# A change to a kernel

A Trainium2 kernel in raw Bass. Each change is traced through the code before it is run; then its result is given, and at the end why.

## The inputs

From the reference program:

~~~python
D_MODEL = 1024
BATCH = 1
SEQ = 1024
DEPTH = 1
CTX_LEN = 256
GRID_W = 64
MIX_WIDTH = D_MODEL
HY_WIDTH = MIX_WIDTH // 2
HG_WIDTH = MIX_WIDTH - HY_WIDTH
HG_HEADS = 4
HG_HEAD_DIM = HG_WIDTH // HG_HEADS
HY_ORDER = 2
HY_SHORT = 3
HY_BANDS = 16
HY_POS_DIM = 2 * HY_BANDS + 1
HY_FILTER_HIDDEN = 64
HY_DECAY_TARGET = 1e-2
HY_FAST_DECAY = 0.3
HY_SLOW_DECAY = 1.5
HY_WINDOW_SHIFT = 0.05
CHUNK = 64
N_EXPERTS = 16
CAPACITY_FACTOR = 2
EXPERT_FF = 2 * D_MODEL
IN_COLS = 3 * HY_WIDTH + 5 * HG_WIDTH
EPS = 1e-6
DEPTH_2 = 2
MIX_W = D_MODEL
FOURIER_W = MIX_W // 4
FOURIER_GROUPS = 4
FOURIER_GD = FOURIER_W // FOURIER_GROUPS
POOL_W = MIX_W // 4
POOL_WINDOWS = (2, 4, 8, 16)
POOL_GD = POOL_W // len(POOL_WINDOWS)
ATTN_W = MIX_W - FOURIER_W - POOL_W
QK_DIM = 64
V_DIM = 2 * QK_DIM
N_HEADS = ATTN_W // V_DIM
QK_W = N_HEADS * 2 * QK_DIM
Q_BLOCK = 128
ROPE_THETA = 10000.0
A_OFF = 0
B_OFF = A_OFF + FOURIER_W
Q_OFF = B_OFF + POOL_W
K_OFF = Q_OFF + QK_W
def setup_inputs(seed=0):
    out = dict(first_inputs(seed))
    for name, value in second_inputs(seed + 1).items():
        if name != "x":
            out[name + "_2"] = value
    return out
def setup_inputs(seed=0):
    import zlib
    import numpy as np
    out = dict(_drawn_inputs(seed))
    spreads = {}
    factors = {'ctx': 8.0,
     'c_ctx': 8.0,
     'hy_conv_b': 5.138,
     'hy_pos_b1': 3.801,
     'hy_freq1': 8.0,
     'hy_pos_b2': 3.218,
     'hy_freq2': 8.0,
     'hy_norm_g': 5.101,
     'hg_lb': 5.534,
     'hg_norm_g': 7.145,
     'norm2_g': 4.88,
     'ctx_2': 2.706,
     'norm_g_2': 4.217,
     'qk_norm_g_2': 8.0,
     'lam_vecs_2': 8.0,
     'subln_g_2': 7.177}
    for name, (base, spread) in spreads.items():
        noise = np.random.default_rng([zlib.crc32(name.encode()), seed]).standard_normal(out[name].shape)
        drawn = base * np.exp(spread * noise) if base else spread * noise
        out[name] = jnp.asarray(drawn.astype(out[name].dtype))
    for name, factor in factors.items():
        out[name] = (out[name] * factor).astype(out[name].dtype)
    return out
~~~

## The kernel

This version passes the check below. Parts that the changes do not touch are left out, as marked.

~~~python
import math
from contextlib import ExitStack, contextmanager
import concourse.bass as bass
import numpy as np
from concourse import mybir
F32 = mybir.dt.float32
F32R = mybir.dt.float32r
BF16 = mybir.dt.bfloat16
U32 = mybir.dt.uint32
ALU = mybir.AluOpType
ACT = mybir.ActivationFunctionType
AX = mybir.AxisListType.X
P = 128
D = 1024
KD = D // P
SEQ = 1024
# ... lines 17 to 21 left out
GRID = 64
# ... lines 23 to 41 left out
        self.sem, self.n = sem, 0
# ... lines 43 to 48 left out
        self.sem, self.base = sem, 0
    def at(self, k):
        return self.base + 16 * k
    def close(self, k):
        self.base += 16 * k
class Core:
# ... lines 55 to 58 left out
        self.dve = Chain(self.sem("dve_step_done"))
        self.act = Chain(self.sem("act_step_done"))
        self.pool = Chain(self.sem("pool_step_done"))
        self.load = [Lane(self.sem(f"load_done_{i}")) for i in range(12)]
# ... lines 63 to 66 left out
    def stored(self, eng, lanes):
        for lane in lanes:
            eng.wait_ge(lane.sem, lane.at(0))
# ... lines 70 to 76 left out
        self.core, self.nc, self.name = core, core.nc, name
# ... lines 78 to 82 left out
    def sb(self, name, shape, dt=F32):
        return self.stack.enter_context(self.nc.sbuf_tensor(f"{self.name}_{name}", shape, dt))
# ... lines 85 to 88 left out
        core = self.core
# ... lines 90 to 97 left out
        core = self.core
        mine, core.used_sems = core.used_sems, []
# ... lines 100 to 143 left out
        raw = [st.sb(f"raw{i}", [P, KD, BANK]) for i in range(RING)]
# ... lines 145 to 271 left out
        self.core, self.nc = core, core.nc
        self.jobs = [("col", g) for g in self.COLS] + [("row", g) for g in self.ROWS] + [("late", i) for i in range(LATE_EARLY)]
        self.N, self.NC, self.NR = len(self.jobs), len(self.COLS), len(self.ROWS)
        self.raw = [st.sb(f"vec{i}", [P, KD // 2, BANK]) for i in range(self.SLOTS)]
# ... lines 276 to 300 left out
        for to, g in self.bias_of:
# ... lines 302 to 349 left out
        core, c0 = self.core, 4 * self.COLS[0]
# ... lines 351 to 385 left out
    def close(self):
        for r in range(2):
            self.kept[r].close((self.N - self.NC) // 2)
# ... lines 389 to 391 left out
        self.core, self.nc = core, core.nc
# ... lines 393 to 430 left out
class LateMods:
    RING, ROWS, N = 3, 4, len(LATE)
    def __init__(self, core, st):
        self.core, self.nc = core, core.nc
        self.raw = [st.sb(f"raw{i}", [P, KD, BANK]) for i in range(self.RING)]
# ... lines 436 to 438 left out
        self.lane, self.kept = core.load[9:9 + self.RING], core.hstore[0:self.ROWS]
    def load(self, sp, j):
        if j >= self.RING:
            sp.wait_ge(self.done, j - self.RING + 1)
        sp.dma_start(self.raw[j % self.RING][:, :, :], late_weights(self.core, LATE_EARLY + j, 0, KD)
                     ).then_inc(self.lane[j % self.RING].sem, 16)
    def products(self, pe, j, k0=0, k1=KD):
        if k0 == 0:
            if j >= 2:
                pe.wait_ge(self.copied, j - 1)
            pe.wait_ge(self.lane[j % self.RING].sem, self.lane[j % self.RING].at(j // self.RING + 1))
# ... lines 450 to 465 left out
    def close(self):
        for r in range(self.RING):
            self.lane[r].close(len(range(r, self.N - LATE_EARLY, self.RING)))
        for r in range(self.ROWS):
            self.kept[r].close(len(range(r, self.N - LATE_EARLY, self.ROWS)))
def stage_front(core, name, segs, order, groups, rope=None, space=None, late=None, given=None, follow=False, mod=None,
# ... lines 472 to 498 left out
    with Stage(core, name) as st:
# ... lines 500 to 557 left out
        def x_loaded(eng, t):
            lane, count = x_lane(t)
            eng.wait_ge(lane.sem, lane.at(count))
# ... lines 561 to 571 left out
        with st.block() as block:
# ... lines 573 to 701 left out
            def _(act):
# ... lines 703 to 719 left out
                def modulate(t):
# ... lines 721 to 724 left out
                    for k in range(4):
                        last = nc.scalar.activation(whole[t % 2][:, k, :], bank[4 + 2 * (t % 2)][:, k * P:(k + 1) * P],
                                                    ACT.Identity, bias=sh[:, k:k + 1], scale=sc[:, k:k + 1])
# ... lines 728 to 987 left out
                        for j in range(sums.NC, sums.NC + sums.NR):
                            if i == sums.last_job(j) + 1:
                                sums.add_bias(dve, j)
                    a, b = rope_at(i - 1), rope_at(i - 2)
                    if a is not None:
                        total(a)
                    if b is not None:
                        rotate(b)
                    if 0 <= i < N and i == final[jobs[i][0]] and jobs[i][0] + 1 < G:
                        for k in range(KD):
                            split_low(jobs[i][0] + 1, k)
        for j in range(RX):
            core.load[j].close(len(range(j, n, RX)) - (1 if ahead and j < 2 else 0))
        for j in range(2 if ahead else 0):
            core.load[8 + j].close(1)
        if late is not None:
            core.load[10].close(3)
        for j in range(KP):
            core.load[RX + j].close(G)
        if vectors:
            sums.close()
        for j in range(RS):
            core.hstore[j].close(len(range(j, len(plain), RS)))
        for j in range(2 if R else 0):
            core.hstore[RS + j].close(stores_of(j, R))
        if space:
            for j in range(2):
                core.store[j].close(NT // 2)
HY_RAW, HY_EARLY = 2, 3
class HyenaStart:
    def __init__(self, core):
        win, wave, w_in, skip = core.filter_in
        rest = win[:, :, :].rearrange("p j c -> p (j c)")
        self.raw = [rest[:, i * SEQ:(i + 1) * SEQ] for i in range(HY_RAW)]
        self.fold = [[rest[:, HY_RAW * SEQ + (2 * i + s) * (SEQ // 2):HY_RAW * SEQ + (2 * i + s + 1) * (SEQ // 2)]
# ... lines 1023 to 1034 stand in the diff
    step(nc.vector.scalar_tensor_tensor(m[:, :, 1:GRID], r[:, :, 0:GRID - 1], w[0], m[:, :, 1:GRID], ALU.mult, ALU.add))
    return nc.vector.scalar_tensor_tensor(m[:, :, 0:GRID - 1], r[:, :, 1:GRID], w[2], m[:, :, 0:GRID - 1], ALU.mult, ALU.add)
def hyena_fold(core, n, tile, natural):
    half = SEQ // 2
    add, sub = core.hyena_start.fold[n % 2]
    lo, hi = tile[:, 1:half], tile[:, SEQ - 1:half:-1] if natural else tile[:, half + 1:SEQ]
    core.nc.gpsimd.tensor_copy(add[:, 0:1], tile[:, half:half + 1])
    core.nc.gpsimd.tensor_copy(sub[:, 0:1], tile[:, 0:1])
    core.nc.gpsimd.tensor_tensor(add[:, 1:half], lo, hi, ALU.add)
    return core.nc.gpsimd.tensor_tensor(sub[:, 1:half], lo, hi, ALU.subtract)
def stage_filter(core, name="filter"):
    nc, io = core.nc, core.io
    HF = NT // 2
    RS = 6
    with Stage(core, name) as st:
        st.sb("inputs", [P, KD * BANK + 4 * D])
        win, wave, w_in, skip = core.filter_in
        tab = [st.sb("cos", [P, NT, SEQ // 2]), st.sb("sin", [P, NT, SEQ // 2])]
        wave_high, hs = st.sb("wave_high", [P, SEQ], F32R), st.sb("hs", [P, SEQ], F32R)
        w_fold = st.sb("w_fold", [P, 2, 2, HY])
        w_high, w_low = (st.sb(k, [P, 2, 2, HY], F32R) for k in ("w_high", "w_low"))
        lag0 = st.sb("lag0", [P, 2])
        fold = [[st.sb(f"sum{o}", [P, NT, HY]), st.sb(f"dif{o}", [P, NT, HY])] for o in range(2)]
        whole, first = [st.sb(f"abs{i}", [P, 2, HY]) for i in range(2)], [st.sb(f"first{i}", [P, HY]) for i in range(2)]
        acc = [st.sb(f"acc{o}", [P, HY]) for o in range(2)]
        eo = [[st.sb(f"{c}{i}", [P, HY]) for i in range(2)] for c in ("even", "odd")]
        gain = [st.sb(f"gain{o}", [P, HY]) for o in range(2)]
        ones = st.sb("ones", [P, P])
        out = [st.sb(f"out{i}", [P, HY]) for i in range(RS)]
        bank = st.banks(8)
        windows, tables, high, split, wfold, whigh, wsplit, taps, windowed, summed, normed, gains, spec, scaled, \
            final, ones_set, absd = (st.sem(k) for k in (
                "windows", "tables", "wave_high", "wave_split", "w_fold", "w_high", "w_split", "taps",
                "windowed", "summed", "normed", "gains", "spec", "scaled", "final", "ones", "abs"))
        core.hyena_start = start = HyenaStart(core)
        conv_done = st.sem("conv")
        pairs = [(o, f, s) for o in range(2) for f in range(HF) for s in range(2)]
        NPAIR = len(pairs) // 2
        with st.block() as block:
            @block.sync
            def _(sp):
# ... lines 1076 to 1079 left out
                for i, (o, f, s) in enumerate(pairs):
                    if i == NPAIR + 1:
                        sp.wait_ge(windowed, 2 * NT)
                        sp.wait_ge(wsplit, 2)
                        for c in range(HY_RAW):
# ... lines 1085 to 1156 left out
            def _(pool):
                core.pool(pool, nc.gpsimd.memset(ones[:, :], 1.0))
                nc.gpsimd.memset(w_low[HFF:P, :, :, :].bitcast(F32), 0.0).then_inc(ones_set, 1)
                for i, (o, f, s) in enumerate(pairs):
# ... lines 1161 to 1168 left out
                    if i in (NPAIR + 5, NPAIR + 6):
                        c = i - NPAIR - 5
                        pool.wait_ge(conv_done, c + 1)
                        hyena_fold(core, c, start.mix[c], True)
            @block.vector
            def _(dve):
# ... lines 1175 to 1249 left out
                for i in range(NPAIR, 2 * NPAIR):
                    scale(i)
                    c = {NPAIR + 2: 0, NPAIR + 3: 1, NPAIR + 6: 2}.get(i)
                    if c is not None:
                        lane = core.load[c % HY_RAW]
                        dve.wait_ge(lane.sem, lane.at(c // HY_RAW + 1))
                        short_conv(core, step, c, start.mix[c]).then_inc(conv_done, 1)
        for j in range(RS):
            core.hstore[j].close(len(range(j, 2 * len(pairs), RS)))
        for j in range(HY_RAW):
            core.load[j].close(len(range(j, HY_EARLY, HY_RAW)))
        core.load[8].close(2)
        core.load[9].close(4)
        core.load[10].close(2)
        core.load[11].close(1)
class HgrnHead:
    def __init__(self, region):
        TL = NT + NC_
        at = [0]
        def take(n):
            at[0] += n
            return region[:, at[0] - n:at[0]]
        tiles = lambda ap: ap.rearrange("p (t c) -> p t c", c=P)
        self.z = [take(TL * P) for d in range(2)]
        self.f = [tiles(z) for z in self.z]
        self.gates = tiles(take(TL * P))
        self.x_flat = take(2 * TL * P)
        self.x = [tiles(self.x_flat[:, d * TL * P:(d + 1) * TL * P]) for d in range(2)]
        self.carry = tiles(take(TL * P))
        self.kx_flat = take(2 * TL * P)
        self.kx = [tiles(self.kx_flat[:, d * TL * P:(d + 1) * TL * P]) for d in range(2)]
        self.k1 = tiles(take(NT * P))
        self.ksum = tiles(take(NT * P))
        self.q = take(NT * P)
        self.kh_flat = [take(TL * P) for d in range(2)]
        self.kh = [tiles(k) for k in self.kh_flat]
        self.whole1, self.last1 = take(TL), take(TL)
        self.dec = [take(TL) for d in range(2)]
        self.rest = region[:, at[0]:]
def stage_hyena(core, name="hyena"):
# ... lines 1290 to 1300 stand in the diff
        def take(n):
            at[0] += n
            return forward[:, at[0] - n:at[0]]
        fwd = [take(4 * TH).rearrange("p (j k) -> p j k", k=TH) for s in range(2)]
        spec = [take(4 * HY).rearrange("p (q c) -> p q c", c=HY) for f in range(RSP)]
        u = [take(4 * HY).rearrange("p (j c) -> p j c", c=HY) for s in range(2)]
        wide = [take(4 * HY) for f in range(2)]
        head = core.hgrn_head = HgrnHead(forward)
        inv = [st.sb("inv_add", [P, FT, TH]), st.sb("inv_sub", [P, FT, TH])]
        fs = start.fold
        G = [st.sb("p", [P, 2 * FT + 1, HY]), st.sb("q", [P, 2 * FT + 1, HY])]
        term = [[st.sb(f"term{i}{j}", [P, HY]) for j in range(4)] for i in range(2)]
        copied = start.spare
        sm, df = term[0][0], term[0][1]
        ones = st.sb("ones", [P, P])
        bank = st.banks(8)
        hg_gates, hg_f, hg_q, hg_log_f, hg_log_k, hg_x, hg_kx, hg_carried, zeroed = (st.sem(k) for k in (
            "hg_sigmoid", "hg_f", "hg_q", "hg_log_f", "hg_log_k", "hg_x", "hg_kx", "hg_carried", "zeroed"))
        (table, lohi, folded, last_folded, turned, u_ready, odd_done, spectrum, half_copied, parted, released, p_ready, q_ready,
         p_summed, p_paired, q_paired, q_last, back, b_copied, used, sided, y_done, squared, ssq, ones_set) = (
             st.sem(k) for k in (
                 "table", "lohi", "folded", "last_folded", "turned", "u_ready", "odd_done", "spectrum", "half_copied", "parted",
                 "released", "p_ready", "q_ready", "p_summed", "p_paired", "q_paired", "q_last", "back", "b_copied",
                 "used", "sided", "y_done", "squared", "ssq", "ones"))
# ... lines 1325 to 1331 stand in the diff
        def unit(n):
            o, i = divmod(n, UN)
            f, s = divmod(i, 2)
            b = ring[o][i % 3]
            return o, f, s, bank[b], bank[b + 1]
        def result(n):
            o, c = divmod(n, CH)
            b = (ring[o][2], ring[o][0], ring[o][1], turning[o])[c]
            return bank[b], bank[b + 1]
        def spectrum_rows(o, s, f):
            return core.spectra[o, s].rearrange("(m f p) c -> f p m c", m=2, p=P)[f]
        def sides(i):
            return [wide[i % 2][:, r * SEQ:(r + 1) * SEQ].rearrange("p (r c) -> p r c", c=GRID) for r in range(2)]
        with st.block() as block:
            @block.sync
            def _(sp):
                tables = {4: ("t_fwd_sub", fwd[1], fwd_table[1]), 6: ("t_inv_add", inv[0], table), 7: ("t_inv_sub", inv[1], table)}
                load_hyena_raw(core, sp, HY_EARLY)
                sp.dma_start(fwd[0], io["t_fwd_add"].rearrange("(j p) k -> p j k", p=P)).then_inc(fwd_table[0], 16)
                for i in range(HY_EARLY + 1, 3 * CH):
                    if i in tables:
                        src, dst, loaded = tables[i]
                        sp.dma_start(dst if i == 4 else dst[:, :, :], io[src].rearrange("(j p) k -> p j k", p=P)
                                     ).then_inc(loaded, 16)
                    if i - RAW >= HY_EARLY:
                        sp.wait_ge(used, i - RAW - HY_EARLY + 1)
                    load_hyena_raw(core, sp, i)
                sp.wait_ge(spectrum, 2 * UN)
                for d in range(2):
                    row = (16 + 4 * d) * P
                    sp.dma_start(head.z[d], core.proj_t[row:row + P, :]).then_inc(core.load[8 + d].sem, 16)
                sp.wait_ge(used, 3 * CH - HY_EARLY)
                sp.dma_start(head.q, core.proj_t[12 * P:13 * P, 0:SEQ]).then_inc(core.load[10].sem, 16)
            @block.gpsimd
            def _(pool):
                core.stored(pool, core.hstore[0:6])
                nc.gpsimd.memset(ones[:, :], 1.0).then_inc(ones_set, 1)
                for o in range(2):
                    for c in range(CH):
# ... lines 1371 to 1373 left out
                        if n >= HY_EARLY:
                            pool.wait_ge(lohi, n + 1 - HY_EARLY)
                        pool.wait_ge(turned, 2 * (n - 1))
                        hyena_fold(core, n, mix[c], o == 0).then_inc(folded, 1)
                    for f in range(FT):
                        F, Q = o * FT + f, o * (FT - 1) + f
# ... lines 1380 to 1389 left out
                        if f == FT - 1:
# ... lines 1391 to 1401 left out
            def _(act):
# ... lines 1403 to 1417 left out
                    act.wait_ge(hg_x, 1)
                    act.wait_ge(zeroed, 2)
                    nc.scalar.activation(head.last1, head.f[1][:, :, P - 1], ACT.Ln)
                    nc.scalar.activation(head.gates[:, :, 0:1], head.carry[:, :, 0:1], ACT.Copy)
                    nc.scalar.activation(head.gates[:, :, 1:P], head.f[1][:, :, 0:P - 1], ACT.Ln).then_inc(hg_log_f, 1)
                def head_carried(act):
                    act.wait_ge(hg_kx, 2)
                    act.wait_ge(hg_x, 2)
                    nc.scalar.activation(head.dec[0], head.x[0][:, :, P - 1], ACT.Exp)
                    nc.scalar.activation(head.kh[0], head.kh[0], ACT.Exp)
                    nc.scalar.activation(head.dec[1], head.whole1, ACT.Exp, scale=-1.0)
                    nc.scalar.activation(head.kh[1], head.kx[1], ACT.Exp).then_inc(hg_carried, 1)
                def place_u(m):
                    c = m % CH
                    for s in range(2):
                        act.wait_ge(turned, 2 * m + s + 1)
                        nc.scalar.activation(u[s][:, :, c * P:(c + 1) * P],
                                             bank[turning[m // CH] + s][:, :].rearrange("p (j c) -> p j c", c=P),
                                             ACT.Copy).then_inc(u_ready, 1)
                def load_spectrum(F):
                    o, f = divmod(F, FT)
                    if F >= RSP:
                        act.wait_ge(q_ready, F - RSP + 1)
                    for s in range(2):
                        act.dma_start(spec[F % RSP][:, 2 * s:2 * s + 2, :], spectrum_rows(o, s, f)
                                      ).then_inc(core.load[4 + F % RSP].sem, 16)
                def copy_half(n):
                    o, f, s, even, odd = unit(n)
                    act.wait_ge(odd_done, n + 1)
                    if n >= 2:
                        act.wait_ge(parted, n - 1)
                    nc.scalar.activation(copied[n % 2], odd[:, :], ACT.Copy).then_inc(half_copied, 1)
                def side_term(i, r):
                    w0, b0 = AT_A["hy_conv_w"], AT_A["hy_conv_b"]
                    if r == 0:
                        lane, count = raw_lane(i)
# ... lines 1454 to 1463 stand in the diff
                    if r == 2:
                        last.then_inc(sided, 1)
                def side_terms(i):
                    for r in range(3):
                        side_term(i, r)
                def copy_result(n):
                    o, c = divmod(n, CH)
                    act.wait_ge(back, n + 1)
                    act.wait_ge(parted, UN * (o + 1))
                    if c >= 2:
                        act.wait_ge(y_done if o else lohi, c - 1 if o else CH - HY_EARLY + c - 1)
                    nc.scalar.activation(copied[n % 2], result(n)[1][:, :], ACT.Copy).then_inc(b_copied, 1)
                def square(c):
                    act.wait_ge(y_done, c + 1)
                    core.act(act, nc.scalar.activation(mix[CH + c][:, :], mix[2 * CH + c][:, :], ACT.Square))
                    nc.scalar.activation(mix[c][:, :], mix[2 * CH + c][:, :], ACT.Copy,
                                         scale=core.col_a[:, AT_A["hy_norm_g"] + c:AT_A["hy_norm_g"] + c + 1]
# ... lines 1481 to 1488 stand in the diff
                        place_u(1)
                        core.stored(act, core.hstore[0:6])
                        for F in range(RSP):
                            load_spectrum(F)
                        place_u(2)
                        place_u(3)
                    for f in range(FT):
                        for s in range(2):
                            if o and f == 0:
                                act.wait_ge(lohi, CH - HY_EARLY + CH - 1 + s)
                            copy_half(UN * o + 2 * f + s)
                            for i, r in SIDES.get((o, 2 * f + s), []):
                                side_term(i, r)
                        if f and FT * o + f + 1 < 2 * FT:
                            load_spectrum(FT * o + f + 1)
                    if o == 0:
                        load_spectrum(FT + 1)
                        copy_result(0)
                        side_terms(8)
                        copy_result(1)
# ... lines 1509 to 1518 stand in the diff
                        copy_result(CH)
                        head_forward_logs(act)
                        copy_result(CH + 1)
                        square(0)
                        head_backward_logs(act)
                        copy_result(CH + 2)
                        square(1)
                        copy_result(CH + 3)
                        square(2)
                        square(3)
                        head_carried(act)
                for c in range(CH):
                    act.wait_ge(core.hstore[c].sem, core.hstore[c].at(1))
            @block.tensor
            def _(pe):
                def turn(n):
                    if n == 2 * CH - 1:
                        pe.wait_ge(last_folded, 1)
                    elif n >= 2:
                        pe.wait_ge(folded, n - 1)
                    if n == CH:
                        pe.wait_ge(lohi, CH - HY_EARLY + 1)
                    for s in range(2):
                        if 2 * n + s >= 2:
                            pe.wait_ge(u_ready, 2 * n + s - 1)
                        for j in range(4):
                            at = j // 2 + 2 * P * (j % 2)
                            last = nc.tensor.transpose(bank[turning[n // CH] + s][:, j * P:(j + 1) * P],
                                                       fs[n % 2][s][:, at:at + 2 * P - 1:2], core.ident[:, :])
                        last.then_inc(turned, 1)
                def forward(n, c0, c1):
                    o, f, s, even, odd = unit(n)
                    i, w = n % UN, slice(c0 * P, c1 * P)
                    if i >= 3:
                        pe.wait_ge(released, n - 2)
                    elif o:
                        pe.wait_ge(lohi, CH - HY_EARLY + i + 2)
                    pe.wait_ge(u_ready, 2 * (CH * o + c1))
                    if n < 2:
                        pe.wait_ge(fwd_table[s], 16)
                    for half, to in ((1, odd), (0, even)):
                        more = half == 0 and s == 0
                        for k in range(2):
                            j = 2 * half + k
                            last = nc.tensor.matmul(to[:, w], fwd[s][:, j, f * P:(f + 1) * P], u[s][:, j, w],
                                                    start=(k == 0), stop=(k == 1 and not more))
                        if more:
                            last = nc.tensor.matmul(to[:, w], ones[0:1, :], u[1][0:1, 0, w], start=False, stop=True)
                        if c1 == CH:
                            last.then_inc(spectrum if half == 0 else odd_done, 1)
                def back_term(n, f, r, h):
                    o, c = divmod(n, CH)
                    a, b, e = slots(o, f)
                    return nc.tensor.matmul(result(n)[r][:, h * HB:(h + 1) * HB], G[r][:, b if h else e, c * P:(c + 1) * P],
                                            inv[r][:, f, h * HB:(h + 1) * HB], start=(f == 0), stop=(f == FT - 1))
                def edge(n, f):
                    o, c = divmod(n, CH)
                    nc.tensor.matmul(result(n)[1][:, 0:1], G[0][:, slots(o, f)[2], c * P:(c + 1) * P], ones[:, 0:1],
                                     start=False, stop=False)
                def first_half(n, f):
                    o = n // CH
                    pe.wait_ge(p_paired, FT * o + f + 1)
                    back_term(n, f, 0, 0)
                    if f < FT - 1:
                        pe.wait_ge(q_paired, (FT - 1) * o + f + 1)
                    else:
                        pe.wait_ge(q_last, o + 1)
                        edge(n, f)
                    back_term(n, f, 1, 0)
                    if f < FT - 1:
                        edge(n, f)
                def second_half(n):
                    for r in range(2):
                        for f in range(FT):
# ... lines 1593 to 1602 stand in the diff
                            pe.wait_ge(released, UN * o + 8)
                            for f in range(FT - 1):
                                first_half(n, f)
                        first_half(n, FT - 1)
                        second_half(n)
                        if o == 0 and c == 2:
                            turn(CH)
                def square_sums(c):
                    pe.wait_ge(squared, c + 1)
                    for t in range(NT):
                        last = nc.tensor.matmul(bank[0][:, NT * c + t:NT * c + t + 1], mix[CH + c][:, t * P:(t + 1) * P],
                                                ones[:, 0:1], start=True, stop=True)
                    return last
                for c in range(3):
                    turn(c)
                pe.wait_ge(ones_set, 1)
                for o in range(2):
                    forward(o * UN, 0, 3)
                    turn(o * CH + 3)
                    forward(o * UN, 3, CH)
                    for i in range(1, UN):
                        forward(o * UN + i, 0, CH)
                    if o == 0:
                        pe.wait_ge(table, 32)
                    inverse(o)
                    if o == 0:
                        turn(CH + 1)
                        turn(CH + 2)
                for c in range(CH):
                    last = square_sums(c)
                last.then_inc(ssq, 1)
            @block.vector
            def _(dve):
                step = lambda ins: core.dve(dve, ins)
                def conv(i):
                    lane, count = raw_lane(i)
                    dve.wait_ge(lane.sem, lane.at(count))
                    short_conv(core, step, i, mix[i]).then_inc(used, 1)
                    dve.wait_ge(used, i - HY_EARLY + 1)
                def conv_with_sides(i):
                    m = mix[i].rearrange("p (r c) -> p r c", c=GRID)
                    before, behind = sides(i)
                    dve.wait_ge(sided, i - HELPED[0] + 1)
                    step(nc.vector.tensor_tensor(m[:, :, 1:GRID], before[:, :, 0:GRID - 1], m[:, :, 1:GRID], ALU.add))
                    nc.vector.tensor_tensor(m[:, :, 0:GRID - 1], behind[:, :, 1:GRID], m[:, :, 0:GRID - 1], ALU.add
                                            ).then_inc(used, 1)
                    dve.wait_ge(used, i - HY_EARLY + 1)
# ... lines 1650 to 1657 left out
                def sum_products(o, f):
                    n, F = UN * o + 2 * f, o * FT + f
                    a, b, e = slots(o, f)
                    lane, t = core.load[4 + F % RSP], term[F % 2]
                    c_, c1_, d_, d1_ = (spec[F % RSP][:, i, :] for i in range(4))
                    u_, v1_ = part(n)
                    dve.wait_ge(lane.sem, lane.at(2 * (F // RSP + 1)))
# ... lines 1665 to 1669 left out
                    nc.vector.tensor_tensor(t[3][:, :], v1_, d1_, ALU.mult).then_inc(released, 1)
                def difference_products(o, f):
                    n, F = UN * o + 2 * f + 1, o * FT + f
                    a, b, e = slots(o, f)
                    t = term[F % 2]
                    c_, c1_, d_, d1_ = (spec[F % RSP][:, i, :] for i in range(4))
# ... lines 1676 to 1680 left out
                    last = f == FT - 1
# ... lines 1682 to 1686 left out
                    if last:
                        dve.wait_ge(q_paired, (FT - 1) * (o + 1))
# ... lines 1689 to 1691 left out
                    dve.sem_inc(released, 1)
# ... lines 1693 to 1696 left out
                def finish(n):
                    o, c = divmod(n, CH)
                    a, b = result(n)[0], copied[n % 2]
                    x = mix[(o + 1) * CH + c]
                    to = x if o else mix[c]
# ... lines 1702 to 1715 left out
                    else:
                        dve.wait_ge(lohi, CH - HY_EARLY + c + 1)
                def head_keys():
                    for d in range(2):
                        dve.wait_ge(hg_gates, d + 1)
                        nc.vector.tensor_scalar(head.z[d], head.z[d], core.lb[:, 1, d * 4:d * 4 + 1], core.lb[:, 0, d * 4:d * 4 + 1],
                                                ALU.mult, ALU.add).then_inc(hg_f, 1)
                    dve.wait_ge(hg_f, 2)
                    step(nc.vector.tensor_scalar(head.k1, head.f[1][:, 0:NT, :], -1.0, 1.0, ALU.mult, ALU.add))
                    step(nc.vector.scalar_tensor_tensor(head.ksum, head.f[0][:, 0:NT, :], 1.0, head.k1, ALU.subtract, ALU.subtract))
                def head_sums(d):
                    flat = lambda ap: ap.rearrange("p t c -> p (t c)")
                    dve.wait_ge(hg_log_f, d + 1)
                    if d == 0:
                        dve.wait_ge(zeroed, 2)
                    scan = nc.vector.tensor_tensor_scan(flat(head.x[d]), flat(head.carry), flat(head.gates), 0.0,
                                                        ALU.mult, ALU.subtract if d else ALU.add)
                    if d:
                        step(scan)
                        scan = nc.vector.tensor_tensor(head.whole1, head.x[1][:, :, P - 1], head.last1, ALU.subtract)
                    scan.then_inc(hg_x, 1)
                    dve.wait_ge(hg_x, d + 1)
                    dve.wait_ge(hg_log_k, d + 1)
                    kx = nc.vector.scalar_tensor_tensor(head.kx[d], head.kx[d], -100.0, head.x[d], ALU.max, ALU.subtract)
                    if d:
                        kx.then_inc(hg_kx, 1)
                    else:
                        step(kx)
                        nc.vector.tensor_tensor(head.kh[0], head.x[0][:, :, P - 1:P].to_broadcast([P, NT + NC_, P]), head.kx[0],
                                                ALU.add).then_inc(hg_kx, 1)
                def last_fold():
                    n = 2 * CH - 1
                    half, tile = SEQ // 2, mix[CH - 1]
                    add, sub = fs[n % 2]
                    dve.wait_ge(turned, 2 * (n - 1))
                    nc.vector.tensor_copy(add[:, 0:1], tile[:, half:half + 1])
                    nc.vector.tensor_copy(sub[:, 0:1], tile[:, 0:1])
                    nc.vector.tensor_tensor(add[:, 1:half], tile[:, 1:half], tile[:, half + 1:SEQ], ALU.add)
                    nc.vector.tensor_tensor(sub[:, 1:half], tile[:, 1:half], tile[:, half + 1:SEQ], ALU.subtract
                                            ).then_inc(last_folded, 1)
# ... lines 1756 to 1782 stand in the diff
                finish(CH + 1)
                finish(CH + 2)
                finish(CH + 3)
                head_sums(1)
# ... lines 1787 to 1793 stand in the diff
            core.load[8 + j].close(1)
        for j in range(CH):
            core.hstore[j].close(1)
def stage_hgrn(core, name="hgrn"):
    nc, io = core.nc, core.io
    H, TL = HG_HEADS, NT + NC_
    ORDER = [[NT + c for c in range(NC_)] + list(range(NT)), [NT + c for c in reversed(range(NC_))] + list(reversed(range(NT)))]
    STEPS = TL - 1
    SB = 4
    NSB = -(-2 * STEPS // SB)
    RIDERS = {(0, 1): (None, 0), (1, 0): (0, 1), (1, 1): (1, 2), (2, 0): (2, 3), (2, 1): (3, 4), (3, 0): (4, None)}
    UT = NT // 2
    NP = 2 * LEVELS
    NB = 2
    with Stage(core, name) as st:
        v = st.sb("v", [P, TL, BANK])
        mask = st.sb("mask", [P, 4 * NB, P])
        S = [[st.sb(f"s{d}{i}", [P, NT, P]) for d in range(2)] for i in range(2)]
        R = [st.sb("r0", [P, NP, UT, P])]
        head = core.hgrn_head
        st.sb("head", [P, 8 * SEQ + 16 * HY])
        sides = lambda ap: ap.rearrange("p (d t c) -> p d t c", d=2, c=P)
        z, gates, carry = head.z, head.gates, head.carry
        X, KX = sides(head.x_flat), sides(head.kx_flat)
        k1, ksum, kh, whole1, last1 = head.k1, [head.ksum], head.kh, head.whole1, head.last1
        q_ = [head.q.rearrange("p (t c) -> p t c", c=P)]
        s0, ob = head.rest[:, 0:P], [head.rest[:, (1 + i) * P:(2 + i) * P] for i in range(2)]
        dec = [head.dec, [st.sb(f"dec{d}", [P, TL])[:, :] for d in range(2)]]
        ksum.append(st.sb("ksum1", [P, NT, P])[:, :, :])
        q_.append(st.sb("q1", [P, NT, P])[:, :, :])
        R.append(st.sb("r1", [P, NP, UT, P]))
        qh = [[st.sb(f"qh{d}{i}", [P, NT, P]) for d in range(2)] for i in range(2)]
        kt = [st.sb(f"kt{i}", [P, SB, P]) for i in range(2)]
        masked = [st.sb(f"masked{i}", [P, 4, P]) for i in range(4)]
        ob += [st.sb(f"ob{i}", [P, P])[:, :] for i in range(2, 4)]
        bank = st.banks(8)
# ... lines 1830 to 1835 left out
        core.out_first = dead[:, 0:BANK].rearrange("p (h c) -> p h c", c=P), dead[:, BANK:2 * BANK]
# ... lines 1837 to 1857 left out
        with st.block() as block:
            @block.sync
            def _(sp):
                def load_z(h):
                    for d in range(2):
# ... lines 1863 to 1866 left out
                        sp.dma_start(z[d][:, :], core.proj_t[row:row + P, :]).then_inc(core.load[d].sem, 16)
                def load_q(h):
# ... lines 1869 to 1872 left out
                    sp.dma_start(q_[h % 2][:, :, :], core.proj_t[row:row + P, 0:SEQ].rearrange("p (t c) -> p t c", c=P)
# ... lines 1874 to 1893 left out
            def _(act):
                def forget_gates(h, d):
# ... lines 1896 to 1901 left out
                    nc.scalar.activation(z[d][:, :], z[d][:, :], ACT.Identity, bias=core.lb[:, 0, c:c + 1],
# ... lines 1903 to 2242 left out
def stage_mix_norm(core, raw, yo, hT, logits, name="mixout"):
# ... lines 2244 to 2247 left out
    with Stage(core, name) as st:
# ... lines 2249 to 2270 left out
        with st.block() as block:
# ... lines 2272 to 2316 left out
            def _(act):
# ... lines 2318 to 2344 left out
                def modulate(t):
                    act.wait_ge(xturned, 2 * t + 1)
                    for k in range(4):
                        last = nc.scalar.activation(hT[:, k, t * P:(t + 1) * P], bank[5][:, k * P:(k + 1) * P],
                                                    ACT.Identity, bias=sh[:, k:k + 1], scale=sc[:, k:k + 1])
# ... lines 2350 to 2519 left out
def stage_router(core, scores, raw, late, name="router"):
# ... lines 2521 to 2632 left out
def stage_moe(core, raw, yo, follow, name="moe"):
    nc, io = core.nc, core.io
    RW, RP = len(raw), 3
    with Stage(core, name) as st:
# ... lines 2637 to 2650 left out
        core.last_scatter = last_scatter
# ... lines 2652 to 2657 left out
        with st.block() as block:
# ... lines 2659 to 2772 left out
            def _(act):
# ... lines 2774 to 2782 left out
                def modulate(e):
                    if e:
                        act.wait_ge(xplaced, 2 * e)
                    for half in range(2):
                        act.wait_ge(xturn, 2 * e + half + 1)
                        for k in range(4 * half, 4 * half + 4):
                            last = nc.scalar.activation(xw[:, k, :], bank[4 + half][:, (k % 4) * P:(k % 4 + 1) * P],
                                                        ACT.Identity, bias=sh[:, k:k + 1], scale=sc[:, k:k + 1])
# ... lines 2791 to 2868 left out
def stage_attend(core, l, tiles_q, y_att, ahead, name):
# ... lines 2870 to 2887 left out
    with Stage(core, name) as st:
# ... lines 2889 to 2902 left out
        with st.block() as block:
            @block.sync
            def _(sp):
                def load_head(h):
                    if h >= 2:
                        sp.wait_ge(scored, 2 * (h - 1) * nq)
                    for m in range(2):
                        lane = core.load[2 + 2 * (h % 2) + m]
                        for dst, src in ((q_parts, core.q_parts), (k_high, core.k_high), (k_low, core.k_low)):
                            sp.dma_start(dst[h % 2][:, m, :].bitcast(F32), src[2 * h + m, :, :]).then_inc(lane.sem, 16)
                core.stored(sp, core.hstore[0:8])
                sp.dma_start(lv[:, :, :], io["lam_vecs_2"][l].partition_broadcast(P)).then_inc(vectors, 16)
                for h in range(HEADS2):
# ... lines 2916 to 2922 left out
                    if h == 1:
                        for dst, src, lane in ahead:
                            sp.dma_start(dst, src).then_inc(core.load[lane].sem, 16)
            @block.tensor
            def _(pe):
                def score(i, m):
                    h, t, k0, k1 = items[i]
                    hb, tok = h % 2, slice(t * P, (t + 1) * P)
                    if i % nq == 0:
                        lane = core.load[2 + 2 * hb + m]
                        pe.wait_ge(lane.sem, lane.at(3 * (h // 2 + 1)))
# ... lines 2934 to 3021 left out
            def _(dve):
# ... lines 3023 to 3026 left out
                def mix(i):
# ... lines 3028 to 3042 left out
                for i in range(steps + 1):
# ... lines 3044 to 3056 left out
                    if 2 <= i <= N + 1:
                        mix(i - 2)
# ... lines 3059 to 3070 left out
def stage_mix2(core, l, segs, a, tab, y_att, y_mix, raw, name):
# ... lines 3072 to 3076 left out
    with Stage(core, name) as st:
        eo = [st.sb(f"eo{i}", [P, 2, BANK]) for i in range(2)]
        tabc = [st.sb(f"tabc{i}", [P, NC_, CTX]) for i in range(2)]
        F = [[st.sb(f"f{cs}{c}", [P, W]) for c in range(2)] for cs in range(2)]
# ... lines 3081 to 3433 left out
    core = Core(nc, io, tap)
    with core.stack:
        core.ident = core.keep("ident", [P, P])
        core.col_a, core.col_b = core.keep("col_a", [P, N_A]), core.keep("col_b", [P, N_B])
        core.col_c = core.keep("col_c", [HFF, 4])
        core.lb = core.keep("lb", [P, 2, 8])
        core.mod1 = core.keep("mod1", [P, 48, 2])
        core.mod2 = [core.keep(f"mod2_{l}", [P, 24, 2]) for l in range(2)]
        core.sc = [core.keep(f"sc{i}", [P, 8]) for i in range(7)]
        core.eps, core.silu = core.keep("eps", [P, 1]), core.keep("silu", [P, 32])
        core.hy_rms, core.hy_rstd = core.keep("hy_rms", [P, NT]), core.keep("hy_rstd", [P, NT])
        core.moe_idx, core.moe_gate = core.keep("moe_idx", [P, E], U32), core.keep("moe_gate", [P, E])
        core.mod_rows = [core.dram("mod_rows1", [2, 48 * P]), core.dram("mod_rows2", [2, 24 * P]),
                         core.dram("mod_rows3", [2, 24 * P])]
# ... lines 3448 to 3452 left out
    core.hy_wave = core.dram("hy_wave", [HFF, SEQ])
    with Stage(core, "first") as st:
        raw, x = st.sb("raw", [P, KD, BANK]), [st.sb(f"x{i}", [P, D]) for i in range(4)]
# ... lines 3456 to 3462 left out
def run_first_projection(core, given):
    io = core.io
    win, (wave, w0, w1, skips) = given
    core.filter_in = win, wave, [w[:, :].rearrange("p (s c) -> p s c", s=2) for w in (w0, w1)], [
        skips[:, o * HY:(o + 1) * HY] for o in range(2)]
# ... lines 3468 to 3477 left out
    core.proj_t = core.dram("proj_t", [24 * P, TOK])
    core.vg = core.dram("vg", [TOK, 2 * BANK])
# ... lines 3480 to 3485 left out
    for src, dst, ctx in ((0, 0, False), (1, 1, False), (2, 2, False), (3, 3, False), (5, 4, True), (6, 5, True)):
        js = []
        for s in range(4):
            row = (dst * 4 + s) * P
            for t0, n in ((0, 512), (512, 512)) + (((SEQ, CTX),) if ctx else ()):
                js.append(("ch", s, t0, n, core.proj_t[row:row + P, t0:t0 + n]))
# ... lines 3492 to 3496 left out
    core.spectra = core.dram("spectra", [2, 2, SEQ, HY])
    stage_filter(core)
def run_hyena(core, out):
    core.mix_t = core.dram("mix_t", [D, SEQ])
    stage_hyena(core)
def run_hgrn(core, out):
    core.hg_o = core.dram("hg_o", [SEQ, HG_HEADS * P])
    stage_hgrn(core)
def run_moe(core, out):
    core.x1 = core.dram("x1", [SEQ, D])
    core.xn2 = core.dram("xn2", [SEQ, D])
    core.scattered = core.sem("moe_scattered")
    core.shared = Stage(core, "shared")
    with Stage(core, "first_head") as sf:
        core.head_parts = [sf.sb(k, [P, 2, TOK], F32R) for k in ("q", "k_high", "k_low")]
        core.head_v = sf.sb("v", [P, NT + NC_, P])
    core.z = core.shared.sb("z", [P, ZN])
    with Stage(core, "moe_w") as sw:
        raw = [core.z[:, ZN - KD * BANK:ZN], core.z[:, 0:KD * BANK], sw.sb("raw2", [P, KD * BANK])]
# ... lines 3516 to 3540 left out
        self.raw = raw[0][:, :].rearrange("p (k n) -> p k n", n=BANK)
# ... lines 3542 to 3557 left out
def run_second_front(core, l, space=None, given=None, ahead=None, mod=None):
# ... lines 3559 to 3561 left out
        core.x2 = core.dram("x2", [SEQ, D])
        core.x3, core.ctx3 = core.dram("x3", [SEQ, D]), core.dram("ctx3", [CTX, D])
        core.a_tok, core.b_t = core.dram("a_tok", [TOK, 256]), core.dram("b_t", [256, TOK])
        core.v_tok = core.dram("v_tok", [TOK, BANK])
        core.q_parts, core.k_high, core.k_low = (core.dram(k, [2 * HEADS2, P, TOK]) for k in ("q_parts", "k_high", "k_low"))
        core.gate_t = core.dram("gate_t", [D, TOK])
# ... lines 3568 to 3594 left out
        run_second_front(core, l, given=(front_raw, [core.z[:, i * D:(i + 1) * D] for i in range(4)]), ahead=tile, mod=mod)
# ... lines 3596 to 3611 left out
        raw = [front_raw[:, 4 * i:4 * i + 4, :] for i in range(2)]
# ... lines 3613 to 3632 left out
def tables():
# ... lines 3634 to 3671 left out
    rows, cols = np.arange(SEQ) // GRID, np.arange(SEQ) % GRID
# ... lines 3673 to 3703 left out
~~~

## The check

Each version is built for the chip and then run in the instruction-level simulator with its race detector on. The run must end, and the outputs must be finite and agree with the reference within bounds. A version can fail by a data race, a semaphore race, a deadlock, NaN or inf, wrong values, a read of memory that it has not written, or a refusal by the build. The simulator fills memory that was never written with NaN and refuses most reads of bytes that still belong to an earlier tile.

## Change 1, to the kernel above

~~~diff
--- before.py
+++ after.py
@@ -1023,12 +1023,17 @@
                       for s in range(2)] for i in range(2)]
         self.mix = [wave[:, :]] + [w[:, :, :].rearrange("p s c -> p (s c)") for w in w_in]
         self.spare = skip
+        self.extra = None
+def hyena_raw(core, i):
+    start = core.hyena_start
+    j = i % HY_RAW if i < HY_EARLY else (1, 0, 2)[(i - HY_EARLY) % 3]
+    return (start.raw[0], start.raw[1], start.extra)[j], core.load[j]
 def load_hyena_raw(core, sp, i):
-    sp.dma_start(core.hyena_start.raw[i % HY_RAW], core.proj_t[i * P:(i + 1) * P, 0:SEQ]
-                 ).then_inc(core.load[i % HY_RAW].sem, 16)
+    raw, lane = hyena_raw(core, i)
+    sp.dma_start(raw, core.proj_t[i * P:(i + 1) * P, 0:SEQ]).then_inc(lane.sem, 16)
 def short_conv(core, step, i, to):
     w0, b0 = AT_A["hy_conv_w"], AT_A["hy_conv_b"]
-    nc, raw = core.nc, core.hyena_start.raw[i % HY_RAW]
+    nc, raw = core.nc, hyena_raw(core, i)[0]
     w = [core.col_a[:, w0 + 12 * j + i:w0 + 12 * j + i + 1] for j in range(3)]
     r, m = raw.rearrange("p (r c) -> p r c", c=GRID), to.rearrange("p (r c) -> p r c", c=GRID)
     step(nc.vector.tensor_scalar(to, raw, w[1], core.col_a[:, b0 + i:b0 + i + 1], ALU.mult, ALU.add))
@@ -1290,11 +1295,12 @@
     nc, io = core.nc, core.io
     CH, TH = HY // P, SEQ // 2
     HB, FT, UN = BANK // 2, TH // P, 2 * TH // P
-    RAW, RSP = HY_RAW, 2
+    RAW, RSP = 3, 2
     HELPED = range(CH + 2, 3 * CH)
     with Stage(core, name) as st:
         start = core.hyena_start
         st.sb("started", [P, KD * BANK + 4 * D])
+        start.extra = st.sb("raw2", [P, SEQ])[:, :]
         mix = start.mix + [st.sb(f"mix{i}", [P, SEQ])[:, :] for i in range(HY_EARLY, 3 * CH)]
         forward = st.sb("forward", [P, 8 * SEQ + 16 * HY])
         at = [0]
@@ -1325,7 +1331,7 @@
         fwd_table = [st.sem("table_add"), st.sem("table_sub")]
         ring, turning = [(2, 4, 6), (2, 4, 0)], (0, 6)
         def raw_lane(i):
-            return core.load[i % RAW], i // RAW + 1 - len(range(i % RAW, HY_EARLY, RAW))
+            return hyena_raw(core, i)[1], (i - HY_EARLY) // RAW + 1
         def slots(o, f):
             a = [[0, 1, 2, 3, 8], [8, 0, 1, 2, 3]][o]
             return a[f], 4 + f, a[4] if f == 0 else a[f - 1]
@@ -1454,10 +1460,10 @@
                         act.wait_ge(lane.sem, lane.at(count))
                         if i - 2 in HELPED:
                             act.wait_ge(used, i - 2 - HY_EARLY + 1)
-                        nc.scalar.activation(mix[i], core.hyena_start.raw[i % RAW], ACT.Identity,
+                        nc.scalar.activation(mix[i], hyena_raw(core, i)[0], ACT.Identity,
                                              scale=core.col_a[:, w0 + 12 + i:w0 + 12 + i + 1], bias=core.col_a[:, b0 + i:b0 + i + 1])
                         return
-                    raw = core.hyena_start.raw[i % RAW].rearrange("p (r c) -> p r c", c=GRID)
+                    raw = hyena_raw(core, i)[0].rearrange("p (r c) -> p r c", c=GRID)
                     j = 2 * (r - 1)
                     last = nc.scalar.activation(sides(i)[r - 1], raw, ACT.Copy,
                                                 scale=core.col_a[:, w0 + 12 * j + i:w0 + 12 * j + i + 1])
@@ -1481,8 +1487,7 @@
                                          ).then_inc(squared, 1)
                     act.wait_ge(squared, c + 1)
                     act.dma_start(core.mix_t[c * P:(c + 1) * P, :], mix[c][:, :]).then_inc(core.hstore[c].sem, 16)
-                SIDES = {(0, 1): [(6, 0)], (0, 2): [(6, 1)], (0, 3): [(6, 2)], (0, 4): [(7, 0)], (0, 5): [(7, 1)], (0, 6): [(7, 2)],
-                         (1, 0): [(11, 0)], (1, 1): [(11, 1)], (1, 2): [(11, 2)]}
+                SIDES = {(0, 1): [(6, 0)], (0, 2): [(6, 1)], (0, 3): [(6, 2)], (0, 4): [(7, 0)], (0, 5): [(7, 1)], (0, 6): [(7, 2)]}
                 for o in range(2):
                     if o == 0:
                         place_u(0)
@@ -1509,10 +1514,11 @@
                         side_terms(9)
                         copy_result(2)
                         place_u(CH)
+                        side_terms(10)
                         copy_result(3)
                         place_u(CH + 1)
                         place_u(CH + 2)
-                        side_terms(10)
+                        side_terms(11)
                         place_u(CH + 3)
                     else:
                         head_gates(act)
@@ -1593,10 +1599,16 @@
                             last = back_term(n, f, r, 1)
                     last.then_inc(back, 1)
                 def inverse(o):
-                    for c in (0, 1, 3):
-                        pe.wait_ge(u_ready if c == 3 else released, 2 * CH * (o + 1) if c == 3 else UN * o + 6 + c)
-                        for f in range(FT - 1):
-                            first_half(CH * o + c, f)
+                    pe.wait_ge(u_ready, 2 * CH * (o + 1))
+                    pe.wait_ge(released, UN * o + 6)
+                    for f in range(FT - 2):
+                        first_half(CH * o, f)
+                        first_half(CH * o + 3, f)
+                    pe.wait_ge(released, UN * o + 7)
+                    for f in range(FT - 2):
+                        first_half(CH * o + 1, f)
+                    for c in (0, 3, 1):
+                        first_half(CH * o + c, FT - 2)
                     for c in range(CH):
                         n = CH * o + c
                         if c == 2:
@@ -1756,27 +1768,25 @@
                 for i in range(HY_EARLY, CH):
                     conv(i)
                     dve.sem_inc(lohi, 1)
-                for i in range(CH, HELPED[0]):
-                    conv(i)
+                conv(CH)
                 for f in range(FT):
                     sum_products(0, f)
                     difference_products(0, f)
+                conv(CH + 1)
                 conv_with_sides(6)
+                conv_with_sides(7)
                 finish(0)
-                conv_with_sides(7)
+                conv_with_sides(8)
                 finish(1)
-                conv_with_sides(8)
+                conv_with_sides(9)
                 finish(2)
+                conv_with_sides(10)
                 finish(3)
                 last_fold()
-                conv_with_sides(9)
+                conv_with_sides(11)
                 for f in range(FT):
                     sum_products(1, f)
-                    if f == 0:
-                        conv_with_sides(10)
                     difference_products(1, f)
-                    if f == 0:
-                        conv_with_sides(11)
                 head_keys()
                 finish(CH)
                 head_sums(0)
@@ -1787,7 +1797,7 @@
                 dve.wait_ge(ssq, 1)
                 nc.vector.tensor_reduce(core.hy_rms[:, :], bank[0][:, 0:NT * CH].rearrange("p (c t) -> p t c", t=NT), AX, ALU.add)
         for j in range(RAW):
-            core.load[j].close(3 * CH // RAW - len(range(j, HY_EARLY, RAW)))
+            core.load[j].close((3 * CH - HY_EARLY) // RAW)
         for j in range(RSP):
             core.load[4 + j].close(2 * 2 * FT // RSP)
         for j in range(3):
~~~

### Trace

1. The hunks in order.
- `HyenaStart` gains `extra`; the new `hyena_raw` maps part i to a buffer and lane; the loader and `short_conv` use it.
- `stage_hyena`: `RAW` 2→3, and a new SBUF tensor `raw2` [128,1024] F32 is created before `mix` and `forward`.
- `raw_lane`: new lane and count.
- `side_term`: raw operands come from `hyena_raw`.
- ACT: part 11 leaves `SIDES`; `side_terms(10)` moves before `copy_result(3)`, and 11 takes its old place.
- PE `inverse`: interleaves results 0 and 3, then 1.
- DVE: conv 5 moves after the order-0 products; parts 6 to 11 move earlier.
- Closing: lanes 0 to 2 close with (12-3)//3.

2. Buffer map. Parts 0,1,2 use raw 0,1,0, as before. Parts 3..11 use 1,0,2,1,0,2,1,0,2. Lane counts are 1 for 3,4,5, 2 for 6,7,8 and 3 for 9,10,11. Each lane gets three loads, and `close` adds 3. `core.load[2]` has no other printed user in this stage (spectra use 4 and 5, the head 8 to 10). The counts agree.

3. Can a load overwrite a raw buffer still being read? SP waits `used, i - RAW - HY_EARLY + 1`, which is i-5, from i=6. Part 6 waits 1 (conv 3, same raw1); part 8 waits 3 (conv 5, raw2); part 11 waits 6 (part 8, raw2). The DVE order 3,4,5,...,11 keeps `used` monotonic. For helped parts, `used` follows `sided`, which follows the ACT reads. Parts 3, 4 and 5 go to buffers whose earlier parts were convolved in the filter, or to the fresh `raw2`, written by DMA before conv 5 reads it. This closes.

4. Does the late conv 5 block anything? SP stops at part 8 until `used` is 3, but the inverse tables go out at i=6 and 7, which need only 1 and 2. ACT sides 6 and 7 need loads behind `used` 1 and 2, available after conv 4. `finish(1)` reads mix[5], written earlier on DVE and followed by `dve.wait_ge(used, i - HY_EARLY + 1)`. No cycle.

5. Is there a cycle in the new ACT/DVE order?
- Side 8 waits `used` 4 (part 6), which DVE gives before `finish(0)`.
- Side 9 waits 5 (part 7), also before `finish(0)`.
- Side 10 waits 6 (part 8), which DVE reaches after `finish(0)`, needing only `b_copied` 1 and `sided` 3.
- `finish(2)` takes `copy_result(2)`, earlier on ACT. Part 10 needs `sided` 5, before `copy_result(3)`.
- Side 11 waits 7 (part 9), while `last_fold` waits `turned` 12, from `turn(5)`; neither needs part 11.
- PE `turn(7)` needs `last_folded`, which precedes part 11 on DVE.
`wide[i%2]` reuse is covered by the same `used` waits. This closes.

6. PE `inverse`, order 0: results 0..3 have bank pairs 6/7, 2/3, 4/5, 0/1. Result 0 reuses unit 5's pair, and `released` 6 covers it; result 3 reuses the turn pair, covered by `u_ready` 8; result 1 reuses unit 6's pair, covered by `released` 7. Order 1 uses 0/1, 2/3, 4/5, 6/7 with 14, 15 and `u_ready` 16. FT=4, so f runs 0,1, then 2, then 3 in the old tail. The Trainium skill's PSUM page says `first_mm` clears bits over the whole bank; each interleaved result owns its banks, so no group clears another's. Per result f still ascends. This closes.

7. Space. In KiB per partition: started 32, raw2 4, mix 9×4=36, forward 16384×4 B=64, inv 16, G 2×18=36, term 16, ones 0.5. The total is 204.5 KiB = 209408 bytes. Printed keeps of known width add about 1.9 KiB; N_A, N_B and some lines are left out. The Trainium skill gives about 208 KiB = 212992 usable, leaving roughly 1.6 KiB for `col_a`, `col_b` and unseen keeps. Probably it fits; it cannot be closed exactly.

8. Does the placement of `raw2` move anything with a fixed address? `HgrnHead(forward)` builds views into `forward`, and `stage_hgrn` keeps using them after `stage_hyena` ends. There the bytes are reserved only by the placeholder `st.sb("head", [P, 8 * SEQ + 16 * HY])`, of the same 64 KiB size. Its offset is v 10×512×4=20 KiB, mask 8×128×4=4, S 4×4=16, plus r0 of NP×4×128×4 = 2·NP KiB.
Before the change `forward` stood at 32+36=68 KiB. With `NP = 2 * LEVELS`, seven levels for a 128 tile give r0 28 KiB and 20+4+16+28=68 KiB. `LEVELS` is not printed, but the sum matches exactly, as two placeholders that must coincide would.

9. After the change `forward` starts at 32+4+36=72 KiB and the views span 72 to 136 KiB. `stage_hgrn` is untouched, so its placeholder covers 68 to 132 KiB. The tensors created next, two `dec` of 40 bytes each and `ksum1` of 4 KiB, start at 132 KiB, inside the last 4 KiB of the views.

10. What lives there? 132 KiB is float 15360 of `forward`. The take order gives z to 2560, gates 3840, x 6400, carry 7680, kx 10240, k1 11264, ksum 12288, q 13312, kh[0] 14592, kh[1] 15872, then whole1, last1 and dec to 15912, then `rest`. So the new `dec` and `ksum1`, floats 15360 to about 16400, cover the end of `kh[1]`, `whole1`, `last1`, head 0's `dec`, `s0`, `ob[0]` and `ob[1]`.

11. Do any waits order these? `ksum[1]` and `dec[1]` are the second half of a double buffer, meant to be written for head 1 while head 0 is in progress. Head 0's `kh[1]` and output buffers are used by other engines and output DMAs. Waits protecting `ksum1` are for its own earlier readers, not for `ob` or `kh`. The hgrn bodies are left out, so the exact first pair is not visible; the overlap itself follows from printed allocations.

12. Ranking. The ring, lanes, side order and inverse order hold. The 4 KiB shift of `forward` against the placeholder in `stage_hgrn` is certain from the sizes, given seven levels. The forecast is accesses to shared bytes that nothing orders, reported as a data race in `stage_hgrn`; wrong values would be second, and a space refusal in `stage_hyena` a smaller risk.

Verdict before the run: it fails with a data race (chance of passing: 7 in 100).

### Result

The version failed with a data race.

~~~text
RaceCondition: Single-core race (core 0)
WRITE(hgrn_ksum1) without proper synchronization with prior op READ(hyena_forward) that updates store_done_hw_0 to 336, but this WRITE only waited on store_done_hw_0 >= 320. The prior op is SDMA packets on HWDGE queue of SP (qSPDynamicHW) engines 0,1,2,3,4,5,6,7,8,9,10,11,12,13,14,15 (#223 on engine 0).
Prior Instruction I-5970 :  SP DMACopy wait:S[stage_110_hgrn_o_copied]>=1 out=[dt.float32@hg_o_set:[[512, 128], [1, 128]]] in=[dt.float32@hyena_forward_set+16040:[[16384, 128], [1, 128]]] queue=qSPDynamicHW mode=Copy oob_is_err=True cce_op=AluOpType.bypass single_packet=False ant_dge_precooked=True  update:S[store_done_hw_0]+=16
Current Instruction I-7616 : DVE TensorScalarPtr wait:S[dve_step_done]>=225 out=[dt.float32@hgrn_ksum1_set:[[1024, 128], [1, 1024]]] in=[dt.float32@hyena_forward_set:[[16384, 128], [1, 1024]], 1, dt.float32@hyena_forward_set+10240:[[16384, 128], [1, 1024]]] op0=AluOpType.subtract reverse0=False op1=AluOpType.subtract reverse1=False apply_transpose=False is_tensor_scalar_addr=False is_scalar_tensor_tensor=True is_tensor_tensor_scan=False negate_second_output=False  update:S[dve_step_done]++1
~~~

## Trying a fix

Steps 8 to 11 found this fault. `hyena_forward_set+16040` is `ob[0]`: `rest` begins at 15912 and `s0` takes 128. The `hgrn_ksum1` write waits for 320 of the 336 counts, so the store that brings it to 336, which reads `ob[0]`, is unordered. `raw2` must follow `forward`, restoring its offset.

~~~diff
--- before.py
+++ after.py
@@ -1301,7 +1301,7 @@
         start = core.hyena_start
         st.sb("started", [P, KD * BANK + 4 * D])
-        start.extra = st.sb("raw2", [P, SEQ])[:, :]
         mix = start.mix + [st.sb(f"mix{i}", [P, SEQ])[:, :] for i in range(HY_EARLY, 3 * CH)]
         forward = st.sb("forward", [P, 8 * SEQ + 16 * HY])
+        start.extra = st.sb("raw2", [P, SEQ])[:, :]
         at = [0]
         def take(n):
~~~

`forward` returns to 68 KiB and ends at 132 KiB, as the placeholder `head` does, so `ksum1` and `dec` lie outside the views. `inv`, `G`, `term` and `ones` keep the failing version's offsets and the total stays 204.5 KiB, which was built. `raw2` now covers 132 to 136 KiB, bytes of `fold` in the filter, away from its pending `out` stores. The early load of part 5 relies on the likely stage-end barrier. A later hidden fault is the remaining risk. Chance of passing: 92 in 100.

The patched version passed the check.

The run confirms that the accesses no longer race; the patched version was not run on a chip. The patch cures the fault by ending the overlap of `ob[0]` and `ksum1`, adds no wait, and gives up no part of the change. Two points rest on left-out lines: the stage-end barrier, which the forecast calls likely, and the start of `head` at 68 KiB, since `LEVELS` is not printed. Moving `head` up by the same 4 KiB, by enlarging a tensor before it, might be another mend, but it was not run, and whether the left-out lines allow that shift cannot be seen.

## Why change 1 failed

The deciding rule is in the message: a compute engine's write to bytes that a pending store still reads needs a wait that covers that store. Before the change no such wait was needed between these two tensors, because the views of `core.hgrn_head` ended where the placeholder did.

On a chip (not run) this is harm: the Trainium skill's DMA page gives the completion semaphore as the ordering a kernel author has, so the store can send out overwritten bytes.

The trace in hindsight. Steps 8 to 10 decided it, and recounted, they hold, with one guess in step 8: the seven levels, as `LEVELS` is not printed. The message's overlap and the pass of the patched version fit it.

Step 4 is false in "at i=6 and 7, which need only 1 and 2": each table DMA precedes its own trip's wait, so they need no `used` count and 1. Its no-cycle finding stands. Step 1's "parts 6 to 11 move earlier" is false for part 6: `conv_with_sides(6)` keeps its place before `finish(0)` and now comes after `conv(CH + 1)`; parts 7 to 11 do move earlier.

Step 11 rested on left-out hgrn bodies, and step 5's `b_copied` count on left-out lines of `finish`; for step 11 the message shows the first pair and how far its wait reached. Step 7's space doubt is settled: the build accepted both the failing and the patched version.

To carry over. When a tensor is added before one whose views a later stage keeps using, add up the offsets of both stages and check that the later placeholder still covers the views.
